# A change to a kernel

A Trainium2 kernel in raw Bass. Each change is traced through the code before it is run; then its result is given, and at the end why.

## The inputs

From the reference program:

~~~python
D_MODEL = 1024
BATCH = 1
SEQ = 512
DEPTH = 1
EXPAND = 2
D_MIX = EXPAND * D_MODEL
HEAD_DIM = 64
D_SSM = D_MIX // 2
D_ATT = D_MIX - D_SSM
H_SSM = D_SSM // HEAD_DIM
H_ATT = D_ATT // HEAD_DIM
SSM_GROUPS = 2
SSM_HPG = H_SSM // SSM_GROUPS
D_STATE = 128
CONV_K = 4
CONV_DIM = D_SSM + 2 * SSM_GROUPS * D_STATE
SSD_CHUNK = 128
DT_MIN = 0.001
DT_MAX = 0.1
ATT_BLOCK = 128
N_EXPERT_GROUPS = 4
EXPERTS_PER_GROUP = 8
N_EXPERTS = N_EXPERT_GROUPS * EXPERTS_PER_GROUP
D_EXPERT = D_MODEL // 4
TOP_K_IN_GROUP = 2
EPS = 1e-6
OFF_Z = 0
OFF_XBC = OFF_Z + D_SSM
OFF_DT = OFF_XBC + CONV_DIM
OFF_Q = OFF_DT + H_SSM
OFF_K = OFF_Q + D_ATT
OFF_V = OFF_K + D_ATT
OFF_F = OFF_V + D_ATT
IN_COLS = OFF_F + H_ATT
kernel_name = "hybrid_ssd_fox_hmoe"
_drawn_inputs = setup_inputs
def setup_inputs(seed: int = 0) -> dict:
    key = jax.random.key(seed)
    ks = jax.random.split(key, 24)
    f32 = jnp.float32
    nrm = lambda k, shp, sc: (jax.random.normal(k, shp, f32) * sc).astype(f32)
    gain = lambda k, shp: 1.0 + 0.05 * jax.random.normal(k, shp, f32)
    dt0 = jnp.exp(jax.random.uniform(ks[5], (DEPTH, H_SSM), f32, np.log(DT_MIN), np.log(DT_MAX)))
    return {
        "x": jax.random.normal(ks[0], (BATCH, SEQ, D_MODEL), f32),
        "norm_mix_w": gain(ks[1], (DEPTH, D_MODEL)),
        "w_in": nrm(ks[2], (DEPTH, D_MODEL, IN_COLS), D_MODEL ** -0.5),
        "conv_w": nrm(ks[3], (DEPTH, CONV_K, CONV_DIM), CONV_K ** -0.5),
        "conv_b": nrm(ks[4], (DEPTH, CONV_DIM), 0.01),
        "dt_bias": dt0 + jnp.log(-jnp.expm1(-dt0)),
        "a_log": jnp.log(jax.random.uniform(ks[6], (DEPTH, H_SSM), f32, 1.0, 16.0)),
        "d_skip": gain(ks[7], (DEPTH, H_SSM)),
        "ssm_norm_w": gain(ks[8], (DEPTH, D_SSM)),
        "q_norm_w": gain(ks[9], (DEPTH, HEAD_DIM)),
        "k_norm_w": gain(ks[10], (DEPTH, HEAD_DIM)),
        "fox_f_bias": 3.0 + 0.5 * jax.random.normal(ks[11], (DEPTH, H_ATT), f32),
        "att_out_norm_w": gain(ks[12], (DEPTH, D_ATT)),
        "w_out": nrm(ks[13], (DEPTH, D_MIX, D_MODEL), D_MIX ** -0.5),
        "norm_ffn_w": gain(ks[14], (DEPTH, D_MODEL)),
        "w_router_group": nrm(ks[15], (DEPTH, D_MODEL, N_EXPERT_GROUPS), D_MODEL ** -0.5),
        "b_router_group": nrm(ks[16], (DEPTH, N_EXPERT_GROUPS), 0.01),
        "w_router_expert": nrm(ks[17], (DEPTH, D_MODEL, N_EXPERTS), D_MODEL ** -0.5),
        "b_router_expert": nrm(ks[18], (DEPTH, N_EXPERTS), 0.01),
        "w_expert_gate": nrm(ks[19], (DEPTH, N_EXPERTS, D_MODEL, D_EXPERT), D_MODEL ** -0.5),
        "w_expert_up": nrm(ks[20], (DEPTH, N_EXPERTS, D_MODEL, D_EXPERT), D_MODEL ** -0.5),
        "w_expert_down": nrm(ks[21], (DEPTH, N_EXPERTS, D_EXPERT, D_MODEL), D_EXPERT ** -0.5),
    }
def setup_inputs(seed=0):
    import zlib
    import numpy as np
    out = dict(_drawn_inputs(seed))
    spreads = {}
    factors = {'conv_b': 4.764, 'b_router_group': 7.827, 'b_router_expert': 6.448}
    for name, (base, spread) in spreads.items():
        noise = np.random.default_rng([zlib.crc32(name.encode()), seed]).standard_normal(out[name].shape)
        drawn = base * np.exp(spread * noise) if base else spread * noise
        out[name] = __import__('jax').numpy.asarray(drawn.astype(out[name].dtype))
    for name, factor in factors.items():
        out[name] = (out[name] * factor).astype(out[name].dtype)
    return out
~~~

## The kernel

This version passes the check below. Parts that the changes do not touch are left out, as marked.

~~~python
from contextlib import ExitStack
import concourse.bass as bass
from concourse import mybir
ALU = mybir.AluOpType
ACT = mybir.ActivationFunctionType
AX = mybir.AxisListType.X
F32 = mybir.dt.float32
F32R = mybir.dt.float32r
BF16 = mybir.dt.bfloat16
I32 = mybir.dt.int32
P = 128
D = 1024
T = 512
TC = T // P
KC = D // P
H = 16
# ... lines 17 to 25 left out
NG, NEG = 4, 8
NE = NG * NEG
DE = 256
EPS = 1e-6
MASKED = -1e30
CAP = 64
# ... lines 32 to 38 stand in the diff
BLK = 512
# ... lines 40 to 57 left out
def hybrid_layer(nc, x, norm_mix_w, w_in, conv_w, conv_b, dt_bias, a_log, d_skip, ssm_norm_w, q_norm_w, k_norm_w,
# ... lines 59 to 61 left out
    x2_dram = nc.dram_tensor("x2_rows", [T, D], F32).ap()
    slots_dram = nc.dram_tensor("slots", [ROUNDS * CAP * NE, 4], I32).ap()
    slots_by_pos = slots_dram.rearrange("(s e) w -> s (e w)", e=NE)
    with ExitStack() as ctx:
# ... lines 66 to 77 left out
        def sem(name):
            if name not in sems:
                sems[name] = ctx.enter_context(nc.semaphore(name))
            return sems[name]
# ... lines 82 to 88 stand in the diff
                         [("gu0", [P, 2, 2, KC, DE], F32), ("dn0", [P, 2, 2, D], F32)]))
        m.update(overlay("region_h", 16, [("hTh", [P, KC, T], F32R)], [("ayTh", [P, KC, T], F32R)],
                         [("xg", [P, 2, D], F32), ("xgT", [P, 2, KC, P], F32)]))
# ... lines 92 to 100 left out
        m.update(overlay("region_t", 14,
# ... lines 102 to 106 left out
                         [("x2T", [P, 2, KC, P], F32), ("lg", [P, TC, NG + NE], F32), ("pick_tok01", [P, 2, 2, CAP], F32)],
                         [("pick_tok23", [P, 2, 2, CAP], F32), ("pad_k", [P, 256], F32), ("pick", [P, 2 * TC, CAP], F32),
# ... lines 109 to 116 stand in the diff
        ident, tri, stri, ones = (sb(n, [P, P]) for n in ("ident", "tri", "stri", "ones"))
# ... lines 118 to 123 left out
        brow = sb("brow", [P, 32])
# ... lines 125 to 133 stand in the diff
        aln, rs_a = (sb(n, [P, 4]) for n in ("aln", "rs_a"))
# ... lines 135 to 143 left out
        inv, gi, gm, zg, pg, m1, i1, m2, i2, e2, e21 = (m["per_token"][:, i, :] for i in range(11))
# ... lines 145 to 147 left out
        dest_i = sb("dest_i", [P, 2, TC], I32)
        pay = sb("pay", [P, 2, TC, 4], I32)
# ... lines 150 to 155 stand in the diff
        raw, wh, wl = m["raw"], m["wh"], m["wl"]
# ... lines 157 to 166 left out
        lg, E12, t12, occ = (m[n] for n in ("lg", "E12", "t12", "occ"))
        def heads(ap, n=HD):
            return ap.rearrange("p (h d) -> p h d", d=n)
        def over(ap, *shape):
            return ap.unsqueeze(len(ap.shape)).broadcast_to(list(shape))
# ... lines 172 to 251 left out
        def pick_tok(c):
            return m["pick_tok01" if c < 2 else "pick_tok23"][:, c % 2]
# ... lines 254 to 268 left out
        def down_in(eng, p, r4):
# ... lines 270 to 273 left out
            eng.wait_ge(sem(f"dn_in{b}"), (p - b) * 16 + 32 * (len(range(b, NPAIR, NDN)) + 1 - NPAIR // 2))
            return m[f"dn{b}"]
        def load_gate_up(sp, p, b, wrap=False, parts=(0, 1, 2, 3)):
# ... lines 277 to 283 left out
        def load_last_gate_up(sp):
            p = NPAIR - 1
            for part in range(2):
                rows = slice(part * KC // 2, (part + 1) * KC // 2)
                for half in range(2):
                    for which, w in ((0, w_expert_gate), (1, w_expert_up)):
                        src = w[0][p + half * NPAIR].rearrange("(p k) f -> p k f", p=P)[:, rows, :]
                        sp.dma_start(m[f"gu{p % NGU}"][:, half, which, rows, :], src).then_inc(sem(f"gu_last{part}"), 16)
        def load_down(sp, p, b, wrap=False):
            e = p % NPAIR if wrap else p
# ... lines 294 to 299 stand in the diff
            with eng.If(over_cap > CAP):
                with eng.Fori(NPAIR // 4, ROUNDS * NPAIR // 4) as it:
# ... lines 302 to 305 left out
        def _(sp):
            def load_chunk(c):
                sp.dma_start(xin[:, c, :], x[c * P:(c + 1) * P, :]).then_inc(sem(f"x_in{c}"), 16)
            def load_step_weights():
                for k, (c0) in enumerate((OFF_DT, OFF_F)):
                    sp.dma_start(wdtf[:, :, k * H:(k + 1) * H],
                                 w_in[:, c0:c0 + H].rearrange("(k p) c -> p k c", p=P)).then_inc(sem("wdtf_in"), 16)
                sp.dma_start(brow[:, 0:H], dt_bias[0].partition_broadcast(P)).then_inc(sem("small_in"), 16)
                sp.dma_start(brow[:, H:], fox_f_bias[0].partition_broadcast(P)).then_inc(sem("small_in"), 16)
# ... lines 315 to 387 left out
            sp.wait_ge(sem("gate_up_done"), 1)
            load_gate_up(sp, NGU, 0, parts=(1, 3))
            for p in range(4, NPAIR + 1):
                if p > 4:
                    sp.wait_ge(sem("down_done"), p - NDN)
                    load_down(sp, p - 1, (p - 1) % NDN)
                if p - NGU < SWEPT:
                    sp.wait_ge(sem("gate_swept"), p - NGU + 1)
                    load_gate_up(sp, p, p % NGU, parts=(0, 2))
                    sp.wait_ge(sem("gate_up_done"), p - NGU + 1)
                    load_gate_up(sp, p, p % NGU, parts=(1, 3))
                    continue
                if p < NPAIR:
                    sp.wait_ge(sem("gate_up_done"), p - NGU + 1)
# ... lines 402 to 405 left out
            sp.wait_ge(sem("most_known"), 1)
            over_cap = sp.value_load(most_i[0:1, 0:1])
            with sp.If(over_cap > CAP):
                sp.wait_ge(sem("gate_up_done"), NPAIR)
                sp.wait_ge(sem("down_done"), NPAIR)
                with sp.Fori(NPAIR // 2, ROUNDS * NPAIR // 2) as it:
                    for b in range(2):
                        sp.wait_ge(sem("gate_up_done"), it * 2 + (b - 1))
                        load_gate_up(sp, it * 2 + b, b, True)
# ... lines 415 to 424 stand in the diff
            def step():
                count[0] += 1
                return count[0]
# ... lines 428 to 431 left out
# ... lines 432 to 446 stand in the diff
# ... lines 447 to 449 left out
            pool.affine_select(out=mask_ssd[:], in_=mask_ssd[:], compare_op=ALU.is_ge, fill=MASKED, base=0,
                               pattern=[[1, P]], channel_multiplier=-1).then_inc(sem("pool_seq"), 1)
            pool.wait_ge(sem("pool_seq"), step())
            pool.affine_select(out=mask_att[:], in_=mask_att[:], compare_op=ALU.is_ge, fill=MASKED, base=0,
                               pattern=[[-1, P]], channel_multiplier=1).then_inc(sem("pool_seq"), 1)
# ... lines 455 to 457 left out
            for part in range(3):
                last = pool.affine_select(out=hsel[:], in_=hsel[:], compare_op=ALU.not_equal, fill=1.0, base=-32 * part,
                                          pattern=[[-1, 32]], channel_multiplier=1)
# ... lines 461 to 467 stand in the diff
            pool.iota(tok[:], [[P, TC]], base=0, channel_multiplier=1, allow_small_or_imprecise_dtypes=True)\
                .then_inc(sem("pool_seq"), 1)
            pool.wait_ge(sem("pool_seq"), step())
            for k in range(2):
                pool.tensor_scalar(tok_off[:, k, :], tok[:], float(-NO_ROW), None, ALU.add).then_inc(sem("pool_seq"), 1)
# ... lines 473 to 479 left out
            pool.memset(init[:].rearrange("p (s w) -> p s w", w=4)[:, :, 0:2], NO_ROW).then_inc(sem("pool_seq"), 1)
            pool.wait_ge(sem("pool_seq"), step())
            pool.dma_start(slots_dram[0:T * NE].rearrange("(p s) w -> p (s w)", p=P), init[:]).then_inc(sem("slots_cleared"), 16)
            pool.dma_start(slots_dram[T * NE:].rearrange("(p s) w -> p (s w)", p=P), init[:, 0:CAP * NE * 4 // P]).then_inc(sem("slots_cleared"), 16)
# ... lines 484 to 509 left out
            def sum_squares(hp):
                pool.wait_ge(sem("ay_squared"), hp + 1)
                if hp:
                    pool.wait_ge(sem("ay_summed"), hp)
                    pool.tensor_tensor(ysum[:], ysum[:], ysq[:], ALU.add).then_inc(sem("ay_summed"), 1)
# ... lines 515 to 517 left out
            pool.tensor_tensor(wr[:], wr[:], over(cvec[:, CV_FFN:CV_FFN + KC], P, KC, NG + NE), ALU.mult).then_inc(sem("wr_scaled"), 1)
            for n in range(N_SO, N_AO):
                for k in range(KC):
# ... lines 521 to 526 left out
                    if n == N_AO - 1 and k == 0:
# ... lines 528 to 534 stand in the diff
                pool.wait_ge(sem("pool_seq"), step())
            flat12 = E12[:].rearrange("p k c e -> p (k c) e")
# ... lines 537 to 540 left out
            def slots_to_dram():
                pool.wait_ge(sem("slots_cleared"), 32)
                pool.wait_ge(sem("payload_ready"), 1)
                for k in range(2):
                    for c in range(TC):
                        pool.indirect_dma_start(
                            out=slots_dram[:, :], out_offset=bass.IndirectOffsetOnAxis(ap=dest_i[:, k, c:c + 1], axis=0),
                            in_=pay[:, k, c, :], in_offset=None).then_inc(sem("slots_moved"), 16)
                pool.wait_ge(sem("slots_moved"), 16 * (2 * TC))
            def held(n):
# ... lines 551 to 577 stand in the diff
                                   slots_by_pos[bass.ds(row, CAP), bass.ds((e + half * NPAIR) * 4, 4)])\
# ... lines 579 to 581 left out
                pool.indirect_dma_start(out=m["xg"][:, j, :], out_offset=None, in_=x2_dram[:, :],
                                        in_offset=bass.IndirectOffsetOnAxis(ap=slot[:, r4, 0:1], axis=0),
                                        bounds_check=T - 1, oob_is_err=False)\
# ... lines 585 to 593 stand in the diff
                                        compute_op=ALU.add).then_inc(sem(f"rows_out{j}"), 16)
            pool.wait_ge(sem("rows_known"), 1)
            gather(0)
# ... lines 597 to 606 stand in the diff
            with pool.If(over_cap > CAP):
                slots_to_dram()
                with pool.Fori(NPAIR // 4, ROUNDS * NPAIR // 4) as it:
                    for r4 in (0, 2):
                        for j in range(2):
                            gather_more(it * 4 + (r4 + j), r4 + j, it * 12 + (3 * r4 + 2 * j - 3 * NPAIR), (it // (NPAIR // 4)) * CAP)
# ... lines 613 to 619 stand in the diff
            def rstd(total, ln, r, name, width):
                lns[0] += 1
                act.activation(ln, total, ACT.Ln, bias=eps[:], scale=1.0 / width).then_inc(sem("mean_ln"), 1)
                act.wait_ge(sem("mean_ln"), lns[0])
                act.activation(r, ln, ACT.Exp, scale=-0.5).then_inc(sem(name + "_rstd"), 1)
            def high(i):
# ... lines 626 to 628 left out
                act.activation(wh[:, i % HL, :], raw[:, i % RAW, :], ACT.Copy).then_inc(sem("w_high"), 1)
# ... lines 630 to 632 left out
            def chunk_high(c):
                for half in range(2):
                    k, t = chunk_cols(c, half)
                    act.wait_ge(sem("x_mixed"), 2 * c + half + 1)
                    act.activation(xTh[:, k, t], hTf[:, k, t], ACT.Copy).then_inc(sem("xT_high"), 1)
# ... lines 638 to 837 left out
            def tokens_copy(p, j):
                act.wait_ge(sem("xg_transposed"), p + 1)
                if not isinstance(p, int) or p >= 2:
                    act.wait_ge(sem("gate_up_done"), p - 1)
# ... lines 842 to 844 left out
            def gate(p, j, rms):
                act.wait_ge(sem("gate_up_done"), p + 1)
# ... lines 847 to 857 stand in the diff
                rows_scale(p, r4 % 2, slot[:, r4, 2:3].bitcast(F32))
# ... lines 859 to 862 left out
            for p in range(NPAIR):
                if p < AHEAD:
# ... lines 865 to 877 stand in the diff
                pe.wait_ge(sem(f"x_in{c}"), 16)
                if c >= 2:
                    pe.wait_ge(sem("xT_low"), 2 * c - 2)
                for k in range(KC):
                    last = pe.transpose(chunk_banks(c)[k // 4][:, k % 4 * P:(k % 4 + 1) * P], xin[:, c, k * P:(k + 1) * P], ident[:])
# ... lines 883 to 889 stand in the diff
                last.then_inc(sem("rstd_rows"), 1)
# ... lines 891 to 943 left out
            def small_sums():
# ... lines 945 to 949 left out
# ... lines 950 to 963 stand in the diff
# ... lines 964 to 1153 left out
            def ranks(c):
                pe.wait_ge(sem("occupied"), c + 1)
# ... lines 1156 to 1162 stand in the diff
                for later in range(c + 1, TC - 1):
                    last = pe.matmul(rank_columns(later), ones[:], occ[:, c, :], start=False, stop=False, skip_group_check=True)
                last.then_inc(sem("ranks_done"), 1)
# ... lines 1166 to 1203 left out
            ranks(3)
            slot_tokens(2)
            slot_tokens(3).then_inc(sem("slots_done"), 1)
            pe.matmul(ps[6][:, 2 * NE:3 * NE], ones[:], turn[:], start=True, stop=False)
            for c in range(TC):
                last = pe.matmul(ps[6][:, 2 * NE:3 * NE], ones[:], occ[:, c, :], start=False, stop=(c == TC - 1))
            last.then_inc(sem("ranks_done"), 1)
            pe.wait_ge(sem("vals_dve"), 1)
            pe.wait_ge(sem("vals_pool"), 1)
            for i in range(2 * TC):
                for half in range(2):
                    last = pe.matmul(ps[0][half * CAP:(half + 1) * CAP, 0:2 * NPAIR].rearrange("p (w e) -> p w e", w=2), pick[:, i, :],
# ... lines 1216 to 1226 stand in the diff
            def gate_up(p, r4):
# ... lines 1228 to 1233 left out
                if isinstance(p, int) and p < SWEPT:
                    for which in range(2):
                        cols = slice(which * DE, (which + 1) * DE)
# ... lines 1237 to 1241 left out
                        last.then_inc(sem("gate_up_done" if which else "gate_swept"), 1)
# ... lines 1243 to 1252 left out
                last.then_inc(sem("gate_up_done"), 1)
# ... lines 1254 to 1260 left out
            def down(p, r4):
                j = r4 % 2
# ... lines 1263 to 1270 stand in the diff
                            r = slice(half * CAP, (half + 1) * CAP)
                            at = q * P + half * CAP
                            last = pe.matmul(ps[6 + nb][r, :], m["hidT"][:, j, at:at + CAP], dn[:, half, q, nb * BLK:(nb + 1) * BLK],
                                             start=(q == 0), stop=(q == 1))
                last.then_inc(sem("down_done"), 1)
            def expert_more(p, r4):
                tokens_transpose(p, r4 % 2)
# ... lines 1278 to 1285 stand in the diff
                hid_transpose(p)
# ... lines 1287 to 1293 left out
        def _(dve):
            count = [0]
            def step():
                count[0] += 1
                return count[0]
            dve.memset(eps[:], EPS).then_inc(sem("eps_set"), 1)
            dve.wait_ge(sem("eps_set"), 1)
            dve.memset(up[:, :, 0:3], 0.0).then_inc(sem("dve_seq"), 1)
            dve.wait_ge(sem("dve_seq"), step())
# ... lines 1303 to 1314 left out
            dve.tensor_copy(cvec[:, 0:KC], ps[7][:, 0:KC]).then_inc(sem("dve_seq"), 1)
            dve.wait_ge(sem("dve_seq"), step())
# ... lines 1317 to 1356 left out
            dve.tensor_copy(cvec[:, KC:], ps[4][:, KC:CV_N]).then_inc(sem("dve_seq"), 1)
            dve.wait_ge(sem("dve_seq"), step())
            dve.scalar_tensor_tensor(out=qkw[:], in0=cvec[:, CV_Q:CV_Q + 1], scalar=HD ** -0.5, in1=cvec[:, CV_K:CV_K + 1],
                                     op0=ALU.mult, op1=ALU.mult).then_inc(sem("dve_seq"), 1)
            dve.wait_ge(sem("dve_seq"), step())
# ... lines 1362 to 1365 left out
                                  brow[:].unsqueeze(1).broadcast_to([P, 2, 32]), ALU.add).then_inc(sem("dve_seq"), 1)
                last = step()
            dve.wait_ge(sem("dve_seq"), last)
            dve.tensor_scalar(u[:, :, H:], u[:, :, H:], -1.0, None, ALU.mult).then_inc(sem("dve_seq"), 1)
            dve.wait_ge(sem("dve_seq"), step())
# ... lines 1371 to 1376 left out
            dve.reciprocal(rw[:], w1[:]).then_inc(sem("dve_seq"), 1)
            dve.wait_ge(sem("dve_seq"), step())
            dve.scalar_tensor_tensor(out=cor[:], in0=w1[:], scalar=-1.0, in1=ew[:], op0=ALU.add, op1=ALU.subtract)\
                .then_inc(sem("dve_seq"), 1)
            dve.wait_ge(sem("dve_seq"), step())
            dve.tensor_tensor(cor[:], cor[:], rw[:], ALU.mult).then_inc(sem("dve_seq"), 1)
            dve.wait_ge(sem("dve_seq"), step())
            dve.wait_ge(sem("dt_acts"), 3)
            dve.tensor_tensor(sp[:], ab[:], cor[:], ALU.subtract).then_inc(sem("dve_seq"), 1)
            dve.wait_ge(sem("dve_seq"), step())
            dve.scalar_tensor_tensor(out=sp[:], in0=u[:], scalar=0.0, in1=sp[:], op0=ALU.max, op1=ALU.add)\
                .then_inc(sem("dve_seq"), 1)
            dve.wait_ge(sem("dve_seq"), step())
# ... lines 1390 to 1392 left out
                .then_inc(sem("dve_seq"), 1)
            dve.wait_ge(sem("dve_seq"), step())
# ... lines 1395 to 1399 left out
            dve.tensor_copy(cum[:], ps[7][:, 0:P].rearrange("p (c h) -> p c h", c=TC)).then_inc(sem("dve_seq"), 1)
            dve.wait_ge(sem("dve_seq"), step())
            dve.tensor_copy(tot[:], ps[7][:, P:2 * P].rearrange("p (c h) -> p c h", c=TC)).then_inc(sem("dve_seq"), 1)
            dve.wait_ge(sem("dve_seq"), step())
            for c in range(TC - 1):
                dve.tensor_tensor(cum[:, c + 1:, H:], cum[:, c + 1:, H:],
                                  tot[:, c:c + 1, H:].broadcast_to([P, TC - 1 - c, H]), ALU.add).then_inc(sem("dve_seq"), 1)
                dve.wait_ge(sem("dve_seq"), step())
            dve.tensor_scalar(cum[:, :, H:], cum[:, :, H:], -1.0, None, ALU.mult).then_inc(sem("dve_seq"), 1)
            dve.wait_ge(sem("dve_seq"), step())
            dve.tensor_scalar(ncum[:], cum[:, :, 0:H], -1.0, None, ALU.mult).then_inc(sem("dve_seq"), 1)
            dve.wait_ge(sem("dve_seq"), step())
            dve.tensor_tensor(res[:, :, 0:H], tot[:, :, 0:H], cum[:, :, 0:H], ALU.subtract).then_inc(sem("ends_known"), 1)
            dve.wait_ge(sem("ends_known"), 1)
            dve.tensor_copy(cb3[:, :, 0:32], cum[:]).then_inc(sem("dve_seq"), 1)
            dve.wait_ge(sem("dve_seq"), step())
            dve.tensor_tensor(u[:], cum[:], cb3[:, :, 0:32], ALU.subtract).then_inc(sem("dve_seq"), 1)
            dve.wait_ge(sem("dve_seq"), step())
            dve.tensor_copy(cb3[:, :, 32:64], u[:]).then_inc(sem("dve_seq"), 1)
            dve.wait_ge(sem("dve_seq"), step())
            dve.tensor_tensor(u[:], u[:], cb3[:, :, 32:64], ALU.subtract).then_inc(sem("dve_seq"), 1)
            dve.wait_ge(sem("dve_seq"), step())
# ... lines 1422 to 1433 left out
                    .then_inc(sem("dve_seq"), 1)
                dve.wait_ge(sem("dve_seq"), step())
# ... lines 1436 to 1438 left out
                        ins.then_inc(sem("dve_seq"), 1)
                        dve.wait_ge(sem("dve_seq"), step())
# ... lines 1441 to 1497 left out
                        .then_inc(sem("dve_seq"), 1)
                    dve.wait_ge(sem("dve_seq"), step())
# ... lines 1500 to 1543 left out
                dve.reciprocal(rinv[:, pair], rsum[:, pair]).then_inc(sem("dve_seq"), 1)
                dve.wait_ge(sem("dve_seq"), step())
# ... lines 1546 to 1601 left out
                ins.then_inc(sem("dve_seq"), 1)
                dve.wait_ge(sem("dve_seq"), step())
# ... lines 1604 to 1629 left out
                dve.wait_ge(sem("ranks_done"), c + 1)
# ... lines 1631 to 1670 left out
            dve.tensor_tensor(gex[:], lg[:, :, 0:NG], over(gm, P, TC, NG), ALU.subtract).then_inc(sem("router_exponents"), 1)
            dve.tensor_tensor(e2, m2, m1, ALU.subtract).then_inc(sem("router_exponents"), 1)
            done(dve.tensor_tensor(pick[:], iota[:].unsqueeze(1).broadcast_to([P, 2 * TC, CAP]),
# ... lines 1674 to 1679 stand in the diff
            dve.wait_ge(sem("router_exps"), 2)
            done(dve.tensor_reduce(zg, gex[:], AX, ALU.add))
# ... lines 1682 to 1684 left out
            gates = pay[:, :, :, 2].bitcast(F32)
            done(dve.tensor_tensor(gates[:, 0, :], inv, pg, ALU.mult))
            done(dve.tensor_tensor(gates[:, 1, :], e2, gates[:, 0, :], ALU.mult))
            dve.tensor_tensor(vals[:, :, 0, :], E12[:].rearrange("p k c e -> p (k c) e"), over(gates.rearrange("p k c -> p (k c)"), P, 2 * TC, NE),
                              ALU.mult).then_inc(sem("vals_dve"), 1)
            dve.wait_ge(sem("slots_done"), 2)
            dve.tensor_copy(slot_scale[:].rearrange("p w e -> p (w e)"), ps[0][:, 0:2 * NPAIR]).then_inc(sem("scales_in_slots"), 1)
            dve.scalar_tensor_tensor(out=dest_i[:], in0=place[:], scalar=float(NE), in1=eid[:], op0=ALU.mult, op1=ALU.add)\
                .then_inc(sem("payload_ready"), 1)
            dve.wait_ge(sem("ranks_done"), TC + 1)
            dve.tensor_reduce(most[:], ps[6][:, 2 * NE:3 * NE], AX, ALU.max).then_inc(sem("dve_seq"), 1)
            dve.wait_ge(sem("dve_seq"), step())
            dve.tensor_copy(most_i[:], most[:]).then_inc(sem("most_known"), 1)
            dve.wait_ge(sem("scales_in_slots"), 1)
            def tokens_copy(p, j):
                dve.wait_ge(sem("xg_transposed"), p + 1)
                if not isinstance(p, int) or p >= 2:
                    dve.wait_ge(sem("gate_up_done"), p - 1)
# ... lines 1703 to 1705 left out
                dve.wait_ge(sem("gate_silu"), p + 1)
                if not isinstance(p, int) or p >= 1:
                    dve.wait_ge(sem("hid_transposed"), p)
                dve.scalar_tensor_tensor(out=m["hid"][:], in0=ps[j][:, DE:], scalar=rms, in1=m["sg"][:], op0=ALU.mult, op1=ALU.mult)\
                    .then_inc(sem("hid_done"), 1)
            def hidT_store(p, j):
                dve.wait_ge(sem("hid_transposed"), p + 1)
# ... lines 1713 to 1723 stand in the diff
                hidT_store(p, r4 % 2)
                rows_scale(p, r4 % 2, slot[:, r4, 2:3].bitcast(F32))
# ... lines 1726 to 1738 stand in the diff
_INS = ["x", "norm_mix_w", "w_in", "conv_w", "conv_b", "dt_bias", "a_log", "d_skip", "ssm_norm_w", "q_norm_w", "k_norm_w",
# ... lines 1740 to 1756 left out
~~~

## The check

Each version is built for the chip and then run in the instruction-level simulator with its race detector on. The run must end, and the outputs must be finite and agree with the reference within bounds. A version can fail by a data race, a semaphore race, a deadlock, NaN or inf, wrong values, a read of memory that it has not written, or a refusal by the build. The simulator fills memory that was never written with NaN and refuses most reads of bytes that still belong to an earlier tile.

## Change 1, to the kernel above

~~~diff
--- before.py
+++ after.py
@@ -32,7 +32,7 @@
 NPAIR = NE // 2
 TURN = 8
 ROUNDS = T // CAP + 1
-NGU, NDN = 3, 4
+NGU, NDN, NXG = 3, 4, 3
 AHEAD = 12
 SWEPT = 2
 NO_ROW = 4 * T
@@ -82,7 +82,7 @@
         m = {}
         m.update(overlay("region_w", 52,
                          [("raw", [P, RAW, BLK], F32), ("wh", [P, HL, BLK], F32R), ("wl", [P, HL, BLK], F32R)],
-                         [("dn1", [P, 2, 2, D], F32), ("gu1", [P, 2, 2, KC, DE], F32)]))
+                         [("dn1", [P, 2, 2, D], F32), ("gu1", [P, 2, 2, KC, DE], F32), ("xg2", [P, D], F32)]))
         m.update(overlay("region_qk", 48,
                          [("xin", [P, TC, D], F32), ("hTf", [P, KC, T], F32), ("xTh", [P, KC, T], F32R)],
                          [("qT", [P, KC, T], F32), ("kT", [P, KC, T], F32), ("X", [P, TC, D], F32)],
@@ -109,8 +109,9 @@
                           ("vals", [P, 2 * TC, 2, NE], F32)],
                          [("pad_r", [P, 5, T], F32), ("per_token", [P, 11, TC], F32), ("goh", [P, TC, NG], F32), ("gex", [P, TC, NG], F32),
                           ("desc", [P, NE], F32), ("E12", [P, 2, TC, NE], F32), ("t12", [P, 2, TC, NE], F32), ("occ", [P, TC, NE], F32)],
-                         [("sg", [P, DE], F32), ("hid", [P, DE], F32), ("hidT", [P, 2, DE], F32), ("yrow", [P, 2, D], F32),
-                          ("slot_rows", [P, NPAIR], I32), ("slot_scale", [P, 2, NPAIR], F32), ("slot", [P, 4, 4], I32)],
+                         [("sg", [P, DE], F32), ("hid", [P, DE], F32), ("hidT", [P, 2, DE], F32), ("yrow", [P, 2, D], F32), ("pad_l", [P, 244], F32),
+                          ("slot_rows", [P, NPAIR], I32), ("first_rows", [P, NPAIR], I32), ("second_rows", [P, NPAIR], I32), ("holds_first", [P, NPAIR], F32), ("first_away", [P, NPAIR], F32),
+                          ("slot_scale", [P, 2, NPAIR], F32), ("slot", [P, 4, 4], I32)],
                          ))
         m.update(overlay("region_z", 16, [("zs", [P, TC, D], F32)], [("dn3", [P, 2, 2, D], F32)]))
         zs = m["zs"]
@@ -125,9 +126,9 @@
         alog, dskip = sb("alog", [P, H]), sb("dskip", [P, H])
         rbias = sb("rbias", [P, NG + NE])
         m.update(overlay("region_d", 3, [(n, [P, TC, 32], F32) for n in ("sp", "lf", "cum", "tot")]
-                         + [(n, [P, TC, H], F32) for n in ("ncum", "ecum", "dte", "etot")], [("turn", [P, NE], F32)]))
+                         + [(n, [P, TC, H], F32) for n in ("ncum", "ecum", "dte", "etot")], [("turn", [P, NE], F32), ("E_first", [P, 2, TC, NE], F32), ("is_first", [P, 2, TC], F32)]))
         sp, lf, cum, tot, ncum, ecum, dte, etot = (m[n] for n in ("sp", "lf", "cum", "tot", "ncum", "ecum", "dte", "etot"))
-        turn = m["turn"]
+        turn, E_first, is_first = m["turn"], m["E_first"], m["is_first"]
         ea = sb("ea", [P, H])
         ssq, rln, rx = (sb(n, [P, 4]) for n in ("ssq", "rln", "rx"))
         yss, yln, rs_s = (sb(n, [P, 4]) for n in ("yss", "yln", "rs_s"))
@@ -150,6 +151,7 @@
         most = sb("most", [P, 1])
         most_i = sb("most_i", [P, 1], I32)
         slot_rows, slot_scale = m["slot_rows"], m["slot_scale"]
+        first_rows, second_rows, holds_first, first_away = m["first_rows"], m["second_rows"], m["holds_first"], m["first_away"]
         slot = m["slot"]
         spare = sb("spare", [1, 1])
         ps = [ctx.enter_context(nc.psum_tensor(f"bank{i}", [P, 512], F32)) for i in range(8)]
@@ -294,6 +296,16 @@
             for half in range(2):
                 src = w_expert_down[0][bass.ds(e + half * NPAIR, 1)].rearrange("e (p k) n -> p (e k n)", p=P)
                 sp.dma_start(m[f"dn{b}"][:, half, :, :].rearrange("p k n -> p (k n)"), src).then_inc(sem(f"dn_in{b}"), 16)
+        def token_rows(p):
+            return m["xg"][:, p % NXG, :] if p % NXG < 2 else m["xg2"][:]
+        def has_first(p):
+            return p % NEG != NEG - 1
+        def has_second(p):
+            return p % NEG != 0
+        def landed(p):
+            return 16 * sum(has_first(q) + has_second(q) for q in range(p % 2, p + 1, 2))
+        def landed_before(p, j):
+            return landed(p - 2) if isinstance(p, int) else (p - j) * 8 + (landed(NPAIR - 1) - 8 * NPAIR)
         def more_experts(eng, expert):
             eng.wait_ge(sem("most_known"), 1)
             over_cap = eng.value_load(most_i[0:1, 0:1])
@@ -415,10 +427,10 @@
                         sp.wait_ge(sem("down_done"), it * 2 + (b - 1))
                         load_down(sp, it * 2 + b, b, True)
                 for j in range(2):
-                    sp.wait_ge(sem(f"rows_out{j}"), 16 * (ROUNDS * NPAIR // 2))
+                    sp.wait_ge(sem(f"rows_out{j}"), 16 * ((ROUNDS - 1) * NPAIR // 2) + landed(NPAIR - 1))
             sp.wait_ge(sem("out_stored"), 16 * TC)
             for j in range(2):
-                sp.wait_ge(sem(f"rows_out{j}"), 16 * (NPAIR // 2))
+                sp.wait_ge(sem(f"rows_out{j}"), landed(NPAIR - 2 + j))
         @block.gpsimd
         def _(pool):
             count = [0]
@@ -432,15 +444,14 @@
             pool.memset(ident[:], 0.0).then_inc(sem("pool_seq"), 1)
             pool.wait_ge(sem("pool_seq"), step())
             pool.affine_select(out=ident[:], in_=ident[:], compare_op=ALU.not_equal, fill=1.0, base=0,
-                               pattern=[[-1, P]], channel_multiplier=1).then_inc(sem("const_ident"), 1)
-            pool.memset(ones[:], 1.0).then_inc(sem("const_ones"), 1)
+                               pattern=[[-1, P]], channel_multiplier=1).then_inc(sem("consts"), 1)
+            pool.memset(ones[:], 1.0).then_inc(sem("consts"), 1)
             lows(0, HL)
-            pool.wait_ge(sem("const_ident"), 1)
-            pool.wait_ge(sem("const_ones"), 1)
+            pool.wait_ge(sem("consts"), 2)
             pool.affine_select(out=tri[:], in_=ones[:], compare_op=ALU.is_ge, fill=0.0, base=0,
-                               pattern=[[1, P]], channel_multiplier=-1).then_inc(sem("const_masks"), 1)
+                               pattern=[[1, P]], channel_multiplier=-1).then_inc(sem("consts"), 1)
             pool.affine_select(out=stri[:], in_=ones[:], compare_op=ALU.is_gt, fill=0.0, base=0,
-                               pattern=[[1, P]], channel_multiplier=-1).then_inc(sem("const_masks"), 1)
+                               pattern=[[1, P]], channel_multiplier=-1).then_inc(sem("consts"), 1)
             pool.tensor_copy(ident_b[:], ident[:]).then_inc(sem("pool_seq"), 1)
             pool.wait_ge(sem("pool_seq"), step())
             pool.memset(mask_ssd[:], 0.0).then_inc(sem("pool_seq"), 1)
@@ -461,7 +472,7 @@
                 if part < 2:
                     last.then_inc(sem("pool_seq"), 1)
                     pool.wait_ge(sem("pool_seq"), step())
-            last.then_inc(sem("const_masks"), 1)
+            last.then_inc(sem("consts"), 1)
             pool.iota(iota[:], [[1, CAP]], base=0, channel_multiplier=0, allow_small_or_imprecise_dtypes=True)\
                 .then_inc(sem("pool_seq"), 1)
             pool.wait_ge(sem("pool_seq"), step())
@@ -528,7 +539,7 @@
                         sum_squares(NHP - 1)
             lows(KC * 13 + HL, NSLOT)
             pool.tensor_scalar(turn[:].rearrange("p (r v) -> p r v", v=TURN), iota[:, 0:TURN].unsqueeze(1).broadcast_to([P, NE // TURN, TURN]),
-                               1.0 / P, None, ALU.mult).then_inc(sem("turn_set"), 1)
+                               1.0 / P, None, ALU.mult).then_inc(sem("consts"), 1)
             pool.wait_ge(sem("f_rstd"), TC)
             for k in range(2):
                 pool.tensor_copy(pay[:, k, :, 3].bitcast(F32), rf[:]).then_inc(sem("pool_seq"), 1)
@@ -551,27 +562,32 @@
                 pool.wait_ge(sem("pool_seq"), n + count[0])
                 pool.tensor_tensor(spare[0:1, 0:1], ones[0:1, 0:1], ones[0:1, 0:1], ALU.mult).then_inc(sem("pool_seq"), 1)
             def gather(p):
-                j = p % 2
-                if p >= 2:
-                    pool.wait_ge(sem("xg_transposed"), p - 1)
-                pool.indirect_dma_start(out=m["xg"][:, j, :], out_offset=None, in_=x2_dram[:, :],
+                if p >= NXG:
+                    pool.wait_ge(sem("y_front"), p - NXG + 1)
+                    pool.wait_ge(sem("y_back"), p - NXG + 1)
+                pool.indirect_dma_start(out=token_rows(p), out_offset=None, in_=x2_dram[:, :],
                                         in_offset=bass.IndirectOffsetOnAxis(ap=slot_rows[:, p:p + 1], axis=0),
-                                        bounds_check=T - 1, oob_is_err=False).then_inc(sem(f"xg_in{j}"), 16)
+                                        bounds_check=T - 1, oob_is_err=False).then_inc(sem(f"xg_in{p % NXG}"), 16)
             def scatter(p):
                 j = p % 2
                 if p:
-                    pool.wait_ge(sem(f"rows_out{1 - j}"), (p + j) * 8)
-                pool.wait_ge(sem("y_scaled_act"), p + 1)
-                pool.wait_ge(sem("y_scaled_dve"), p + 1)
-                pool.indirect_dma_start(out=out[:, :], out_offset=bass.IndirectOffsetOnAxis(ap=slot_rows[:, p:p + 1], axis=0),
-                                        in_=m["yrow"][:, j, :], in_offset=None, bounds_check=T - 1, oob_is_err=False,
-                                        compute_op=ALU.add).then_inc(sem(f"rows_out{j}"), 16)
+                    pool.wait_ge(sem(f"rows_out{1 - j}"), landed(p - 1))
+                pool.wait_ge(sem("y_front"), p + 1)
+                pool.wait_ge(sem("y_back"), p + 1)
+                if has_first(p):
+                    pool.indirect_dma_start(out=out[:, :], out_offset=bass.IndirectOffsetOnAxis(ap=first_rows[:, p:p + 1], axis=0),
+                                            in_=m["yrow"][:, j, :], in_offset=None, bounds_check=T - 1, oob_is_err=False)\
+                        .then_inc(sem(f"rows_out{j}"), 16)
+                if has_second(p):
+                    pool.indirect_dma_start(out=out[:, :], out_offset=bass.IndirectOffsetOnAxis(ap=second_rows[:, p:p + 1], axis=0),
+                                            in_=m["yrow"][:, j, :], in_offset=None, bounds_check=T - 1, oob_is_err=False,
+                                            compute_op=ALU.add).then_inc(sem(f"rows_out{j}"), 16)
             def gather_more(p, r4, n, row):
                 j, e = r4 % 2, p % NPAIR
                 pool.wait_ge(sem("xg_transposed"), p - 1)
-                pool.wait_ge(sem(f"rows_out{j}"), (p - j) * 8)
-                pool.wait_ge(sem("y_scaled_act"), p - 1)
-                pool.wait_ge(sem("y_scaled_dve"), p - 1)
+                pool.wait_ge(sem(f"rows_out{j}"), landed_before(p, j))
+                pool.wait_ge(sem("y_front"), p)
+                pool.wait_ge(sem("y_back"), p)
                 held(n)
                 for half in range(2):
                     pool.dma_start(slot[half * CAP:(half + 1) * CAP, r4, :],
@@ -585,9 +601,9 @@
                     .then_inc(sem(f"xg_in{j}"), 16)
             def scatter_more(p, r4, n):
                 j = r4 % 2
-                pool.wait_ge(sem(f"rows_out{1 - j}"), (p + j) * 8)
-                pool.wait_ge(sem("y_scaled_act"), p + 1)
-                pool.wait_ge(sem("y_scaled_dve"), p + 1)
+                pool.wait_ge(sem(f"rows_out{1 - j}"), (p + j) * 8 + (landed(NPAIR - 1) - 8 * NPAIR))
+                pool.wait_ge(sem("y_front"), p + 1)
+                pool.wait_ge(sem("y_back"), p + 1)
                 held(n)
                 pool.indirect_dma_start(out=out[:, :], out_offset=bass.IndirectOffsetOnAxis(ap=slot[:, r4, 1:2], axis=0),
                                         in_=m["yrow"][:, j, :], in_offset=None, bounds_check=T - 1, oob_is_err=False,
@@ -597,10 +613,10 @@
             gather(1)
             pool.wait_ge(sem("out_stored"), 16 * TC)
             gather(2)
-            gather(3)
+            pool.wait_ge(sem("rows_known"), 3)
             for p in range(NPAIR):
-                if p + 4 < NPAIR:
-                    gather(p + 4)
+                if p + NXG < NPAIR:
+                    gather(p + NXG)
                 scatter(p)
             pool.wait_ge(sem("most_known"), 1)
             over_cap = pool.value_load(most_i[0:1, 0:1])
@@ -613,7 +629,7 @@
                         for j in range(2):
                             scatter_more(it * 4 + (r4 + j), r4 + j, it * 12 + (3 * r4 + 4 + j - 3 * NPAIR))
                 for j in range(2):
-                    pool.wait_ge(sem(f"rows_out{j}"), 16 * (ROUNDS * NPAIR // 2))
+                    pool.wait_ge(sem(f"rows_out{j}"), 16 * ((ROUNDS - 1) * NPAIR // 2) + landed(NPAIR - 1))
         @block.scalar
         def _(act):
             lns = [0]
@@ -847,11 +863,16 @@
                 if not isinstance(p, int) or p >= 1:
                     act.wait_ge(sem("hid_done"), p)
                 act.activation(m["sg"][:], ps[j][:, 0:DE], ACT.Silu, scale=rms).then_inc(sem("gate_silu"), 1)
+            def keep_first(p):
+                if p == 0:
+                    act.wait_ge(sem("rows_known"), 3)
+                act.wait_ge(sem("xg_transposed"), p + 1)
+                act.activation(token_rows(p), token_rows(p), ACT.Copy, scale=holds_first[:, p:p + 1]).then_inc(sem("first_kept"), 1)
             def rows_scale(p, j, gates):
                 act.wait_ge(sem("down_done"), p + 1)
                 if not isinstance(p, int) or p >= 2:
-                    act.wait_ge(sem(f"rows_out{j}"), (p - j) * 8)
-                act.activation(m["yrow"][:, j, 0:BLK], ps[6][:], ACT.Copy, scale=gates).then_inc(sem("y_scaled_act"), 1)
+                    act.wait_ge(sem(f"rows_out{j}"), landed_before(p, j))
+                act.activation(m["yrow"][:, j, 0:BLK], ps[6][:], ACT.Copy, scale=gates).then_inc(sem("y_front"), 1)
             def expert_more(p, r4):
                 tokens_copy(p, r4 % 2)
                 gate(p, r4 % 2, slot[:, r4, 3:4].bitcast(F32))
@@ -865,13 +886,16 @@
                     gate(p + 1, (p + 1) % 2, slot_scale[:, 1, p + 1:p + 2])
                 if p < NPAIR - 2:
                     tokens_copy(p + 2, p % 2)
-                rows_scale(p, p % 2, slot_scale[:, 0, p:p + 1])
+                if has_first(p):
+                    keep_first(p)
+                else:
+                    rows_scale(p, p % 2, slot_scale[:, 0, p:p + 1])
                 if AHEAD <= p < NPAIR - 1:
                     gate(p + 1, (p + 1) % 2, slot_scale[:, 1, p + 1:p + 2])
             more_experts(act, expert_more)
         @block.tensor
         def _(pe):
-            pe.wait_ge(sem("const_ident"), 1)
+            pe.wait_ge(sem("consts"), 1)
             pe.wait_ge(sem("vec_in"), 16)
             pe.transpose(ps[7][:, 0:KC], vecs[0:KC, :], ident[0:KC, 0:KC]).then_inc(sem("cvec_done"), 1)
             def chunk_transpose(c):
@@ -883,7 +907,7 @@
                     if k % 4 == 3:
                         last.then_inc(sem("x_turned"), 1)
             def rstd_rows():
-                pe.wait_ge(sem("const_ones"), 1)
+                pe.wait_ge(sem("consts"), 2)
                 for c in range(TC):
                     pe.wait_ge(sem("rstd_diag"), c + 1)
                     last = pe.matmul(ps[4][:, c * P:(c + 1) * P], ones[:], m["sq"][:, c * P:(c + 1) * P], start=True, stop=True)
@@ -950,14 +974,14 @@
                 last.then_inc(sem("dtf_rows"), 1)
             def small_cums():
                 pe.wait_ge(sem("logs_known"), 1)
-                pe.wait_ge(sem("const_masks"), 2)
-                pe.wait_ge(sem("const_ones"), 1)
+                pe.wait_ge(sem("consts"), 4)
+                pe.wait_ge(sem("consts"), 2)
                 flat = lf[:].rearrange("p c h -> p (c h)")
                 pe.matmul(ps[7][:, 0:P], tri[:], flat, start=True, stop=True)
                 pe.matmul(ps[7][:, P:2 * P], ones[:], flat, start=True, stop=True).then_inc(sem("cums_done"), 1)
             def small_rows():
                 pe.wait_ge(sem("parts_known"), 1)
-                pe.wait_ge(sem("const_masks"), 3)
+                pe.wait_ge(sem("consts"), 5)
                 for c in range(TC):
                     last = pe.transpose(ps[5][0:96, :].bitcast(BF16)[:, c * P:(c + 1) * P], cb3[:, c, :], ident_b[:])
                 last.then_inc(sem("crow_done"), 1)
@@ -1156,7 +1180,7 @@
                 if 0 < c < TC - 1:
                     pe.wait_ge(sem("placed"), c)
                 if c == 0:
-                    pe.wait_ge(sem("turn_set"), 1)
+                    pe.wait_ge(sem("consts"), 6)
                     for later in range(TC - 1):
                         pe.matmul(rank_columns(later), ones[:], turn[:], start=(later == 0), stop=False, skip_group_check=True)
                 last = pe.matmul(rank_columns(c), stri[:], occ[:, c, :], start=False, stop=True, skip_group_check=True)
@@ -1216,11 +1240,16 @@
                                      vals[:, i, :, half * NPAIR:(half + 1) * NPAIR], start=(i == 0), stop=(i == 2 * TC - 1))
             last.then_inc(sem("slots_done"), 1)
             def tokens_transpose(p, j):
-                pe.wait_ge(sem(f"xg_in{j}"), (p - j) * 8 + 16)
+                if isinstance(p, int):
+                    pe.wait_ge(sem(f"xg_in{p % NXG}"), 16 * (p // NXG + 1))
+                    tokens = token_rows(p)
+                else:
+                    pe.wait_ge(sem(f"xg_in{j}"), (p - j) * 8 + (16 * len(range(j, NPAIR, NXG)) + 16 - 8 * NPAIR))
+                    tokens = m["xg"][:, j, :]
                 if not isinstance(p, int) or p >= 1:
                     pe.wait_ge(sem("xgT_act"), p)
                     pe.wait_ge(sem("xgT_dve"), p)
-                rows = m["xg"][:, j, :].rearrange("t (p k) -> t k p", k=KC)
+                rows = tokens.rearrange("t (p k) -> t k p", k=KC)
                 for k in range(KC):
                     last = pe.transpose(ps[2 + k // 4][:, (k % 4) * P:(k % 4 + 1) * P], rows[:, k, :], ident[:])
                 last.then_inc(sem("xg_transposed"), 1)
@@ -1263,8 +1292,8 @@
                 pe.wait_ge(sem("hidT_stored"), p + 1)
                 dn = down_in(pe, p, r4)
                 if not isinstance(p, int) or p >= 1:
-                    pe.wait_ge(sem("y_scaled_act"), p)
-                    pe.wait_ge(sem("y_scaled_dve"), p)
+                    pe.wait_ge(sem("y_front"), p)
+                    pe.wait_ge(sem("y_back"), p)
                 for nb in range(2):
                     for q in range(2):
                         for half in range(2):
@@ -1278,8 +1307,17 @@
                 gate_up(p, r4)
                 hid_transpose(p)
                 down(p, r4)
+            def split_rows():
+                pe.wait_ge(sem("rows_known"), 2)
+                for c in range(TC):
+                    for k in range(2):
+                        for half in range(2):
+                            last = pe.matmul(ps[7][half * CAP:(half + 1) * CAP, 0:NPAIR], pick_tok(c)[:, k, :],
+                                             E_first[:, k, c, half * NPAIR:(half + 1) * NPAIR], start=(c == 0 and k == 0), stop=(c == TC - 1 and k == 1))
+                last.then_inc(sem("slots_done"), 1)
             tokens_transpose(0, 0)
             gate_up(0, 0)
+            split_rows()
             for p in range(NPAIR):
                 if p < AHEAD:
                     gate_up(p + 1, p + 1)
@@ -1674,6 +1712,12 @@
                                    over(place[:].rearrange("p k c -> p (k c)"), P, 2 * TC, CAP), ALU.is_equal))
             dve.wait_ge(sem("slots_done"), 1)
             dve.tensor_scalar(slot_rows[:], ps[5][:, 0:NPAIR], float(NO_ROW), None, ALU.add).then_inc(sem("rows_known"), 1)
+            dve.tensor_tensor(is_first[:, 0, :], i1, i2, ALU.is_gt).then_inc(sem("dve_seq"), 1)
+            dve.tensor_tensor(is_first[:, 1, :], i2, i1, ALU.is_gt).then_inc(sem("dve_seq"), 1)
+            step()
+            dve.wait_ge(sem("dve_seq"), step())
+            dve.tensor_tensor(E_first[:].rearrange("p k c e -> p (k c) e"), E12[:].rearrange("p k c e -> p (k c) e"),
+                              over(is_first[:].rearrange("p k c -> p (k c)"), P, 2 * TC, NE), ALU.mult).then_inc(sem("rows_known"), 1)
             for k, at in ((0, i1), (1, i2)):
                 dve.tensor_scalar(eid[:, k, :], at, -1.0, float(NE), ALU.mult, ALU.add).then_inc(sem("dve_seq"), 1)
                 step()
@@ -1713,11 +1757,30 @@
                 if not isinstance(p, int) or p >= 2:
                     dve.wait_ge(sem("down_done"), p - 1)
                 dve.tensor_copy(m["hidT"][:, j, :], ps[4][:, 0:DE]).then_inc(sem("hidT_stored"), 1)
+            def rows_split():
+                dve.wait_ge(sem("slots_done"), 3)
+                dve.tensor_scalar(first_rows[:], ps[7][:, 0:NPAIR], float(NO_ROW), None, ALU.add).then_inc(sem("dve_seq"), 1)
+                dve.tensor_scalar(holds_first[:], ps[7][:, 0:NPAIR], 0.0, None, ALU.is_lt).then_inc(sem("dve_seq"), 1)
+                dve.tensor_scalar(first_away[:], ps[7][:, 0:NPAIR], 0.0, float(NO_ROW), ALU.is_lt, ALU.mult).then_inc(sem("dve_seq"), 1)
+                step()
+                step()
+                dve.wait_ge(sem("dve_seq"), step())
+                dve.scalar_tensor_tensor(out=second_rows[:], in0=ps[5][:, 0:NPAIR], scalar=float(NO_ROW), in1=first_away[:],
+                                         op0=ALU.add, op1=ALU.add).then_inc(sem("rows_known"), 1)
+            def rows_finish(p, j, gates):
+                dve.wait_ge(sem("down_done"), p + 1)
+                dve.wait_ge(sem("first_kept"), sum(has_first(q) for q in range(p + 1)))
+                if p >= 2:
+                    dve.wait_ge(sem(f"rows_out{j}"), landed_before(p, j))
+                for nb in range(2):
+                    cols = slice(nb * BLK, (nb + 1) * BLK)
+                    dve.scalar_tensor_tensor(out=m["yrow"][:, j, cols], in0=ps[6 + nb][:], scalar=gates, in1=token_rows(p)[:, cols],
+                                             op0=ALU.mult, op1=ALU.add).then_inc(sem("y_back" if nb else "y_front"), 1)
             def rows_scale(p, j, gates):
                 dve.wait_ge(sem("down_done"), p + 1)
                 if not isinstance(p, int) or p >= 2:
-                    dve.wait_ge(sem(f"rows_out{j}"), (p - j) * 8)
-                dve.tensor_scalar(m["yrow"][:, j, BLK:], ps[7][:], gates, None, ALU.mult).then_inc(sem("y_scaled_dve"), 1)
+                    dve.wait_ge(sem(f"rows_out{j}"), landed_before(p, j))
+                dve.tensor_scalar(m["yrow"][:, j, BLK:], ps[7][:], gates, None, ALU.mult).then_inc(sem("y_back"), 1)
             def expert_more(p, r4):
                 tokens_copy(p, r4 % 2)
                 gated(p, r4 % 2, slot[:, r4, 3:4].bitcast(F32))
@@ -1726,13 +1789,17 @@
             tokens_copy(0, 0)
             tokens_copy(1, 1)
             gated(0, 0, slot_scale[:, 1, 0:1])
+            rows_split()
             for p in range(NPAIR):
                 hidT_store(p, p % 2)
                 if p < AHEAD:
                     gated(p + 1, (p + 1) % 2, slot_scale[:, 1, p + 1:p + 2])
                 if p < NPAIR - 2:
                     tokens_copy(p + 2, p % 2)
-                rows_scale(p, p % 2, slot_scale[:, 0, p:p + 1])
+                if has_first(p):
+                    rows_finish(p, p % 2, slot_scale[:, 0, p:p + 1])
+                else:
+                    rows_scale(p, p % 2, slot_scale[:, 0, p:p + 1])
                 if AHEAD <= p < NPAIR - 1:
                     gated(p + 1, (p + 1) % 2, slot_scale[:, 1, p + 1:p + 2])
             more_experts(dve, expert_more)
~~~

### Trace

1. Hunks in order.
- Constants: `NXG = 3`.
- `region_w`: adds `xg2`.
- `region_t`, last list: `pad_l`, then `first_rows`, `second_rows`, `holds_first`, `first_away`.
- `region_d`: `E_first` and `is_first` beside `turn`.
- Helpers: `token_rows`, `has_first`, `has_second`, `landed`, `landed_before`.
- SP: `rows_out` totals.
- Pool: four constant semaphores become `consts`; gather uses three buffers; scatter becomes a plain write plus an accumulate.
- ACT: `keep_first`; in the main loop `rows_scale` runs only where `has_first` is false.
- PE: `consts` waits, `tokens_transpose` source, and `split_rows` into `ps[7]`.
- DVE: `E_first`, `rows_split`, `rows_finish`.

2. `consts`. The Pool increments run ident 1, ones 2, tri 3, stri 4, hsel (last part) 5, turn 6. PE waits 1 for ident, 2 for ones, 4 for tri and stri, 5 and 6. Could the wait for 1 be met by ones instead of ident? Both come from the one Pool queue, which the Trainium skill's PSUM page calls strict FIFO, and the old `const_masks` wait of 2 had the same shape with a third increment behind it. The GPSIMD page warns that consecutive Pool instructions are no barrier between cores, but an instruction's own increment fires once all eight cores are done, and each core takes ident before ones. The numbers match. Waits on the old names in unseen lines cannot be checked.

3. Space. `region_w`: dn1 16384 + gu1 32768 + xg2 4096 = 53248 = 52 KiB exactly. `region_t` last list: 1024 + 1024 + 2048 + 8192 + 976 + 5*64 + 128 + 64 = 13776, under 14336. `region_d`: 128 + 1024 + 32 = 1184, under 3072. All fit. The exact 52 KiB also suggests that each list of a region starts at byte 0.

4. `xg2` lies on the last 4 KiB of the weight staging. Its first writer, `gather(2)`, follows `pool.wait_ge(sem("out_stored"), 16 * TC)`, after the output projection has used those weights. That closes it for those weights.

5. Counts, with NEG = 8. `has_first` is false at p = 7 and 15, `has_second` at p = 0 and 8. So `landed(0)` = 16, `landed(1)` = 32, `landed(14)` = `landed(15)` = 14*16 = 224. `landed_before(16, 0)` = 128 + (224 - 128) = 224. `scatter_more` at p = 17, j = 1 waits for `rows_out0` at 144 + 96 = 240 = 224 + 16, the first extra scatter. These agree.

6. Two writers of `y_front`: DVE for p = 0..6, ACT at p = 7. ACT at 7 waits for `down_done` 8, and `down(7)` first waits for `y_front` 7. DVE at 8 waits for `down_done` 9, behind `y_front` 8. The increments are ordered, so no semaphore race is there.

7. Gather reuse: `gather(3)` refills buffer 0 after `y_front` 1 and `y_back` 1, both set by `rows_finish(0)`, the last reader. The middle trip p = 7 has no `keep_first`, and its rows are read only by the transpose, which precedes `down(7)`. `gather(10)` waits for 8 of each. `keep_first` waits for `xg_transposed`, so its in-place scaling comes after the PE read, and `first_kept` at p = 8 is 8 on both sides.

8. Two DMAs per scatter go to `out` with no wait between them. Are rows shared? A slot holding a first token gets `second_rows` of at least 2048, which is dropped; a slot holding a second gets `first_rows` = 2048. A token has two experts of one group, and the smaller index is met first, so its first and second are in different p, ordered by `rows_out`. Rows are disjoint.

9. Bank 7: `split_rows` writes columns 0:16 on both halves, and `rows_split` reads them after `slots_done` 3. `down(0)` overwrites bank 7 only after `hidT_stored` 1, which DVE issues behind `rows_split`'s last wait. Ordered. `rows_finish` takes one PSUM tensor and one SBUF tensor, which is legal.

10. `region_t` operands of `split_rows`: `pick_tok(c)`. Who owns those bytes when PE reads them? `pick_tok01` sits at 8192 + 576 = 8768 to 9792, inside `yrow[1]`, first written after `down(1)`, later on PE. `pick_tok23` is first in its list: [P,2,2,64] F32, bytes 0 to 1024. `sg` is first in the last list: [P,256] F32, bytes 0 to 1024. They are the same bytes.

11. When is `sg` first written? `gate(0)` on ACT: `act.wait_ge(sem("gate_up_done"), p + 1)`, so 1; the `hid_done` wait is skipped at p = 0; then `act.activation(m["sg"][:], ...)`. `gate_up_done` reaches 1 at the end of `gate_up(0, 0)`. PE's order is `tokens_transpose(0, 0)`, `gate_up(0, 0)`, `split_rows()`. The c = 2 and c = 3 matmuls, trips 9 to 16 of 16, read `pick_tok23` after that increment. Before the change, the printed reads of it, `slot_tokens(2)` and `slot_tokens(3)`, came before `gate_up(0, 0)` on PE.

12. Does another wait hold ACT back? `slots_done` 3 signals the end of `split_rows`, but `gate` does not wait on it, and only DVE's `rows_split` does. ACT cannot wait for `rows_known` 3 before `gate(0)`: DVE's `gated(0, ...)` needs `gate_silu` 1 and stands before `rows_split`, so that would deadlock. `keep_first(0)` does wait for `rows_known` 3, but after `gate(0)`.

13. One path remains: if ACT copies tokens of p = 1 before `gate(0)`, as DVE does, it waits for `xg_transposed` 2. The PE call of `tokens_transpose(1, ...)` is in left-out lines. It must precede `hid_transpose(0)`, since DVE copies p = 1 before `gated(0)`. The printed calls leave only the bodies of `gate_up(0)` or `gate_up(1)` for it. `expert_more` transposes p itself and then calls `gate_up(p, r4)`, and `tokens_transpose(0, 0)` likewise precedes `gate_up(0, 0)`, so a body that transposed its own p would repeat the work; a prefetch of p + 1 inside `gate_up(0)` fits, and that is before `split_rows`. Then the wait for 2 gives no order. The ACT prologue itself is also left out.

14. Effect: ACT's Silu output may land in `pick_tok23` while PE is reading it as the stationary operand for c = 2 and 3. On an unlucky schedule the row numbers would also be wrong, but the unordered write and read stand on any schedule.

15. Remaining places: `E_first` (bytes 128 to 1152 of `region_d`) covers sp, lf and part of cum, all from the mixing stage that ended before routing. `slot_rows` lies above `occ`, so `pad_l` keeps the late `occ` reads safe. Line 108's tile in the middle list is unseen.

16. Weighing: counts, banks and semaphores agree. The one open overlap is `sg` against `pick_tok23`, read by `split_rows` behind the `gate_up_done` that lets ACT write. The forecast is a data race in SBUF, with the unseen transpose of p = 1 as the only thing that could order it.

Verdict before the run: it fails with a data race (chance of passing: 17 in 100).

### Result

The version failed with a data race.

~~~text
RaceCondition: Single-core race (core 0)
WRITE(s_sg) without proper synchronization with prior op READ(s_pick_tok23) which is PE instruction #2541, but this WRITE is only synchronized with PE instructions through #2531.
Prior Instruction I-5875 :  PE Matmult out=[dt.float32@bank7_set+32768:[[512, 64], [1, 16]]] in=[dt.float32@s_E_first_set+80:[[256, 128], [1, 16]], dt.float32@s_pick_tok23_set:[[256, 128], [1, 64]]] start_tensor_calc=False stop_tensor_calc=False tile_size=(128, 64) tile_position=(0, 64) 
Current Instruction I-2372 : ACT Activation wait:S[gate_up_done]>=1 out=[dt.float32@s_sg_set:[[256, 128], [1, 256]]] in=[dt.float32@bank0_set:[[512, 128], [1, 256]], 0, dt.float32@s_slot_scale_set+16:[[32, 128], [1, 1]], 0] func=ActivationFunctionType.Silu  update:S[gate_silu]++1
~~~

## Trying a fix

Steps 10 and 11 found this. `gate_up_done` 1 covers PE through #2531; #2541 is the tenth `split_rows` matmul (c = 2, k = 0, half = 1), reading `s_pick_tok23` under I-2372's `s_sg` write. Every `split_rows` read must precede that increment.

~~~diff
--- before.py
+++ after.py
@@ -1317,6 +1317,6 @@
                 last.then_inc(sem("slots_done"), 1)
             tokens_transpose(0, 0)
+            split_rows()
             gate_up(0, 0)
-            split_rows()
             for p in range(NPAIR):
                 if p < AHEAD:
~~~

All sixteen matmuls now precede the increment that admits `sg`. No count or space changes. `rows_known` 2 needs nothing from `gate_up(0, 0)`, so no deadlock should arise, and bank 7 is likely free, since PE has already waited for `vals_dve`, behind `router_exps` 2. The remaining risk is a hidden fault further on, chiefly the plain and accumulating scatters that are in flight together on `out`, or the rows of `xg2` that a gather leaves out. Chance of passing: 72 in 100.

The patched version passed the check.

The pass confirms the order that the patch supplies; the patched version was not run on a chip. It cures the fault. In return PE now waits for `rows_known` 2 and issues the split matmuls before `gate_up(0, 0)`. That bank 7 is free at the new place rested on left-out lines; the pass bears it out. "Every `split_rows` read must precede that increment" is too strong: only the eight reads of trips 9 to 16 touch `pick_tok23`, and a wait of ACT's `gate(0)` for `slots_done` 3 would order them too. No other printed place needs mending.

## Why change 1 failed

The deciding rule, from the message and the Trainium skill's overview page, is that engines are ordered only by semaphores: a write is held back from a read by an increment raised after that read, not by one raised before it.

The overlay stands in the passing kernel too. There the printed reads, `slot_tokens(2)` and `slot_tokens(3)`, come before `gate_up(0, 0)` on the same queue.

On a chip Silu output could replace the row selectors while PE still reads them; no chip run shows how often.

The trace in hindsight. Steps 10 and 11 decided it, and both hold.

One remark is false: step 15 calls line 108's tile unseen, but line 108 is the printed line that begins with `pick_tok23`, and with `vals` on line 109 of the diff that list (`pick_tok23`, `pad_k`, `pick`, `vals`) is complete. The verdict did not rest on it.

Step 12 rules out a wait of ACT for `rows_known` 3 before `gate(0)`, and rightly. It does not weigh a wait for `slots_done` 3, which needs nothing from ACT's `gate(0)`.

Step 13 rested on left-out lines: the place of `tokens_transpose(1, ...)` and the ACT prologue. The result settles that doubt, since ACT is ordered only through an instruction ahead of all the split matmuls. Step 3's words "each list of a region starts at byte 0" were inferred from one list; the reported conflict bears them out for `sg` and `pick_tok23`.

The trace named no second fault, and the patched version showed none.

To carry over. When a change adds a late read of an overlaid tile, find the first write of every tile on the same bytes, and check that this write waits, directly or through another engine, for an increment raised after the new read, not only for one raised before it.
